# A change to a kernel

A Trainium2 kernel in raw Bass. Each change is traced through the code before it is run; then its result is given, and at the end why.

## The inputs

From the reference program:

~~~python
D_MODEL = 1024
BATCH = 1
SEQ = 1024
DEPTH = 2
DEC_BATCH = 8
DEC_SEQ = 1
PAST_LEN = 1024
PAGE_SIZE = 128
N_A_LAYERS = DEPTH // 2
N_B_LAYERS = DEPTH - N_A_LAYERS
D_RNN = D_MODEL
LRU_HEADS = 8
LRU_BLOCK = D_RNN // LRU_HEADS
LRU_CONV_W = 4
LRU_C = 8.0
N_HEADS = 16
HEAD_DIM = 64
N_KV_HEADS = 4
GROUP = N_HEADS // N_KV_HEADS
Q_WIDTH = N_HEADS * HEAD_DIM
L_CMP = 32
D_CMP = 16
CMP_HIDDEN = 128
L_SEL = 64
TOP_N = 8
WINDOW = 512
Q_BLOCK = 128
ROT_DIM = HEAD_DIM // 4
ROPE_THETA = 500000.0
N_KV_SLOTS = 4
D_FF = 3 * D_MODEL
FFN_CONV_W = 3
N_MOD = 6
EPS = 1e-6
NEG_INF = -1e30
FORCED_SCORE = 1e6
kernel_name = 'hawk_nsa_yoco_decode_step'
~~~

The reference program's inputs, by name, type and shape:

~~~text
x_prompt: float32 [1, 1024, 1024]
x_sample: float32 [8, 1, 1024]
c_prompt: float32 [1, 1024]
c_sample: float32 [8, 1024]
cache_nsa_kv: float32 [80, 128, 4, 4, 64]
page_table: int32 [8, 8]
state_nsa_win: float32 [8, 512, 2, 4, 64]
state_lru_h: float32 [1, 8, 1024]
state_lru_conv: float32 [1, 8, 3, 1024]
state_ffn_conv: float32 [2, 8, 2, 6144]
w_mod: float32 [2, 1024, 6144]
b_mod: float32 [2, 6144]
g_norm: float32 [2, 4, 1024]
w_lru_in: float32 [1, 1024, 2048]
b_lru_in: float32 [1, 2048]
w_lru_conv: float32 [1, 4, 1024]
b_lru_conv: float32 [1, 1024]
w_lru_gate: float32 [1, 2, 8, 128, 128]
b_lru_gate: float32 [1, 2, 1024]
lru_lambda: float32 [1, 1024]
w_lru_out: float32 [1, 1024, 1024]
g_kv: float32 [1024]
w_mod_kv: float32 [1024, 2048]
b_mod_kv: float32 [2048]
w_kv: float32 [1024, 1536]
pe_cmp: float32 [2, 32, 64]
w_cmp1: float32 [2, 2048, 128]
b_cmp1: float32 [2, 128]
w_cmp2: float32 [2, 128, 64]
w_nsa_qg: float32 [1, 1024, 1072]
w_nsa_out: float32 [1, 1024, 1024]
w_ffn_in: float32 [2, 1024, 6144]
w_ffn_conv: float32 [2, 3, 6144]
b_ffn_conv: float32 [2, 6144]
w_ffn_out: float32 [2, 3072, 1024]
~~~

## The kernel

This version passes the check below. Parts that the changes do not touch are left out, as marked.

~~~python
import numpy as np
import concourse.bass as bass
from concourse import mybir
F32 = mybir.dt.float32
F32R = mybir.dt.float32r
I32 = mybir.dt.int32
ALU = mybir.AluOpType
ACT = mybir.ActivationFunctionType
AXX = mybir.AxisListType.X
ds = bass.ds
P = 128
D = 1024
# ... lines 13 to 64 left out
def build(nc, a, o):
# ... lines 66 to 86 left out
    rms = sb("rms", [P, TOK])
    spots["cos"] = at[0]
    cosT = sb("cosT", [P, TOK])
    sinT = sb("sinT", [P, TOK])
    ts = sb("ts", [P, KT, NS])
    misc = sb("misc", [P, 8])
    deps, zero, one = misc[:, 0:1], misc[:, 1:2], misc[:, 2:3]
    ones = one.broadcast_to([P, P])
    mark, dmark, pmark = misc[0:1, 3:4], misc[0:1, 4:5], misc[0:1, 5:6]
    k_new = sb("k_new", [P, 2, 2, NS])
    spots["v_new"] = at[0]
    v_new = sb("v_new", [NS, 2, 256])
    csil = sb("csil", [P, 96], offset=spots["v_new"])
    fold = sb("fold", [P, NC], offset=spots["v_new"] + 384)
    mt = sb("mt", [P, 2, TOK], offset=spots["cos"])[:, :, 0:NPR]
    mr = sb("mr", [P, 2, P], offset=spots["v_new"] + 512)
    sp2 = sb("sp2", [P, KT], offset=spots["v_new"] + 1536)
    sp2n = sb("sp2n", [P, KT], offset=spots["v_new"] + 1568)
    lhalf = sb("lhalf", [P, 1], offset=spots["v_new"] + 1600)
    rst = sb("rst", [P, KT + 1], offset=spots["v_new"] + 1664)
    assert at[0] <= 229368, at[0]
    def view(name, region, shape, dt=F32, at_byte=0):
        assert at_byte + 4 * int(np.prod(shape[1:])) <= REG * 5
        return sb(name, shape, dt, offset=reg[region] + at_byte)
    def pack(names, region):
        out, off = {}, 0
        for n, shape, dt in names:
            out[n] = view(n, region, shape, dt, off)
            off += (4 * int(np.prod(shape[1:])) + 31) // 32 * 32
        assert off <= REG, off
        return out
    X = view("X", 4, [P, KT, TOK])
    HA = [view("hA_hi", 1, [P, KT, TOK], F32R), view("hA_lo", 2, [P, KT, TOK], F32R)]
    SS = [view("s_hi", 0, [P, KT, TOK], F32R), view("s_lo", 3, [P, KT, TOK], F32R)]
    HB = [view("hB_hi", 2, [P, KT, WIDE], F32R), view("hB_lo", 3, [P, KT, WIDE], F32R)]
    OS = [view("o_lo", 2, [P, KT, TOK], F32R), view("o_hi", 3, [P, KT, TOK], F32R)]
    XQ = view("xq", 4, [P, KT * TOK + 16])
    QR = XQ[:, 0:KT * TOK].rearrange("p (k t) -> p k t", t=TOK)
    Y = view("gelu_y", 3, [P, KT, TOK])
    O1 = view("O1", 1, [P, KT, TOK])
    O0 = view("O0", 0, [P, KT, TOK])
    G = [view("g_hi", 1, [P, PAIRS, TOK], F32R), view("g_lo", 1, [P, PAIRS, TOK], F32R, REG // 2)]
    mw = [view(f"mw{i}", 1 + i // 2, [P, 4, 1024], F32, i % 2 * 16384) for i in range(4)]
    mrow = view("mrow", 3, [P, 4, 512])
    cT = view("cT", 3, [P, KT * NC], F32, 8192)
    def norm_bufs(region):
        return pack([(f"{n}_{region}", [P, TOK], F32) for n in ("sq0", "sq1", "t0", "t1", "h0", "h1")], region)
    NB = {r: norm_bufs(r) for r in (0, 1, 2)}
    WX = [(view(f"wx_hi{r}", r, [P, 1024], F32R, 16640), view(f"wx_lo{r}", r, [P, 1024], F32R, 20736)) for r in range(2)]
    F = pack([("ua", [P, WIDE + 2], F32), ("ub", [P, WIDE + 2], F32), ("wsum", [P, 48], F32), ("bq", [P, 2], F32), ("za", [P, TOK], F32), ("zb", [P, TOK], F32),
              ("gel", [P, TOK], F32), ("g32", [P, TOK], F32), ("fst", [P, 48, 2, NS], F32),
              ("fsc", [P, 48, NS], F32), ("utail", [P, 48, 10], F32)], 4)
    L = pack([("lu", [P, TOK + 3], F32), ("uc", [P, TOK], F32), ("hs", [P, TOK], F32), ("tr", [P, TOK], F32),
              ("ti", [P, TOK], F32), ("lq", [P, TOK], F32), ("am", [P, TOK], F32), ("gw", [P, 256], F32),
              ("lst", [P, KT, 3, NS], F32), ("lh0", [P, KT, NS], F32), ("lsc", [P, KT, NS], F32),
              ("ltail", [P, KT, 11], F32), ("hlast", [P, KT, NC], F32)], 4)
    def kvbuf(name, shape, dt, off):
        return view(name, 0, shape, dt, off)
    K2 = [kvbuf("k2_k", [P, 8, 4, 64], F32, 0), kvbuf("k2_v", [P, 8, 4, 64], F32, 8192)]
    KH = [kvbuf("k_sel", [P, 2, NPR], F32, 16384), kvbuf("k_win", [P, 2, NPR], F32, 24576)]
    VT = [kvbuf("v_sel", [P, QT, 256], F32, 49152), kvbuf("v_win", [P, QT, 256], F32, 57344)]
    kb = [kvbuf(f"kb{i}", [P, WIDE], F32, 33024 + 4192 * i) for i in range(2)]
    kx = kvbuf("kx", [P, WIDE], F32, 33024 + 2 * 4192)
    perm = kvbuf("perm", [P, P], F32, 65536)
    aw = [wbase]
    def awbuf(name, shape, dt=F32):
        ap = sb(name, shape, dt, offset=aw[0])
        aw[0] += (4 * int(np.prod(shape[1:])) + 31) // 32 * 32
        assert aw[0] <= wbase + 24576
        return ap
    selm = awbuf("selm", [P, 4, QT, 16])
    gtok = awbuf("gtok", [P, QT, 48])
    gsmp = awbuf("gsmp", [NS, 48])
    wmask = awbuf("wmask", [P, 640])
    pt = [awbuf(f"pt{i}", [P, 2, 512]) for i in range(2)]
    mt2 = [view("mt2_even", 3, [P, 2, NPR]), view("mt2_odd", 3, [P, 2, NPR], F32, 8192)]
    qpk, qsw = kvbuf("qpk", [P, TOK], F32, 33024), kvbuf("qsw", [P, TOK], F32, 33024 + 4192)
    mr2 = kvbuf("mr2", [P, 2, P], F32, 41216)
    csil2, fold2 = kvbuf("csil2", [P, 96], F32, 46016), kvbuf("fold2", [P, NC], F32, 46400)
    nmx, psm = awbuf("nmx", [P, 16, 2]), awbuf("psm", [P, 16, 2])
    RING = 32
    ring = [kvbuf(f"ring{h}", [P, RING * P], F32, 32768 * h) for h in range(2)]
    pbuf = [kvbuf(f"pbuf{i}", [P, NPR], F32, 4096 * i) for i in range(2)]
    C = pack([("w1k", [P, 16, P], F32), ("w1v", [P, 16, P], F32), ("w2", [P, 2, 64], F32), ("pe", [P, 64], F32),
              ("hid", [P, 2, 4, 64], F32), ("kc", [P, 2, 2, 64], F32), ("vc", [P, 2, P], F32),
              ("cadd", [P, QT, 64], F32), ("cmul", [P, QT, 64], F32), ("m1", [P, QT, 16], F32), ("m2", [P, QT, 16], F32),
              ("im0", [P, 2, 64], F32), ("im", [P, 2, 2, 4, 16], F32), ("top", [P, 8, 8], F32), ("im2", [P, 2, 4, 16], F32), ("imt", [P, 2, 2, 64], F32),
              ("cm", [P, 8], F32), ("cs", [P, 8], F32), ("ct", [P, 4, P], F32)], 3)
    C["b1c"] = misc[:, 6:8]
    OC = view("oc", 2, [P, KT, TOK])
    vall = view("vall", 0, [P, NS, PAGES, 256])
    sbuf_s = [view(f"pages{i}", 3 + i, [P, PAGES, 768]) for i in range(2)]
    skw = [view(f"kwin{i}", 3 + i, [P, 2, 512], F32, 24576) for i in range(2)]
    vwin = view("vwin", 3, [P, NS, 4, 256])
    pT = view("pT", 4, [P, 13, P])
    pnT = view("pnT", 4, [NS, 2, P], F32, 13 * 512)
    s_s = view("s_s", 4, [P, 1025], F32, 28672)
    wo_raw = view("wo_raw", 4, [P, 1024], F32, 8192)
    WO = (view("wo_hi", 4, [P, 1024], F32R, 12288), view("wo_lo", 4, [P, 1024], F32R, 16384))
    spot = [at[0]]
    at[0] = wbase + 24576
    def run_of(start, limit, items):
        off = start
        out = []
        for n, shape, dt in items:
            out.append(sb(n, shape, dt, offset=off))
            off += (4 * int(np.prod(shape[1:])) + 31) // 32 * 32
        assert off <= limit, (off, limit)
        return out
    (sw1k, sw2, sE, kcs, s_c, s_hm, s_smp, sg48, sgate, snm, ssum, sim_, stop_, sim2, ssel, pnew, ptab) = run_of(
        spots["rms"], spots["rms"] + 3 * 4128,
        [("sw1k", [P, 16, P], F32), ("sw2", [P, 2, 64], F32), ("sE", [NS, P], F32), ("kcs", [P, 2, 63], F32), ("s_c", [P, 64], F32),
         ("s_hm", [P, 16], F32), ("s_smp", [P, NS], F32), ("sg48", [P, 3, 16], F32), ("sgate", [P, 3], F32), ("snm", [P, 3], F32),
         ("ssum", [P, 3], F32), ("sim_", [P, 17], F32), ("stop_", [P, 8], F32), ("sim2", [P, 17], F32), ("ssel", [P, 17], F32),
         ("pnew", [P, 2, NS], F32), ("ptab", [1, NS * PAGES], I32)])
    aw0 = wbase
    vcs, qp0, qp1 = run_of(aw0 + 3776, aw0 + 16384, [("vcs", [P, NS, 256], F32), ("qpad0", [P, NS, 2, 32], F32),
                                                     ("qpad1", [P, NS, 2, 32], F32)])
    sw1v = sb("sw1v", [P, 16, P], offset=aw0 + 16384)
    qpad = [qp0, qp1]
    shid = sb("shid", [P, 2, 4, 64], offset=aw0)
    s_w = sb("s_w", [P, 513], offset=aw0 + 3776 + 2 * 8192)
    PA = nc.alloc_psum_tensor("PA", [P, NCH, 512], F32).ap()
    PB = nc.alloc_psum_tensor("PB", [P, NCH, 512], F32).ap()
    PC = nc.alloc_psum_tensor("PC", [P, 512], F32).ap()
    PD = nc.alloc_psum_tensor("PD", [P, 512], F32).ap()
    PS = [PA, PB]
    S = {}
    def sem(n):
        if n not in S:
            S[n] = nc.alloc_semaphore(n)
        return S[n]
    q_dram = [nc.dram_tensor(f"q_dram{i}", [2 * P, TOK], F32, kind="Internal").ap() for i in range(3)]
    x_dram = nc.dram_tensor("x_dram", [P, KT * TOK], F32, kind="Internal").ap()
    block = nc.Block()
    block.__enter__()
    def mcol(slot, c):
        return modT[:, PLACE[slot] * KT + c, 0:1]
    def mrows(slot):
        return modT[:, PLACE[slot] * KT:(PLACE[slot] + 1) * KT, :]
    def msamp(slot):
        return modT[:, PLACE[slot] * KT:(PLACE[slot] + 1) * KT, 1:NC]
    def rows_of(pe, landed, bank, cs=csil, tiles=mt, loaded="mt_in"):
        pe.wait_ge(sem(loaded), landed)
        for k in range(KT):
            q = 32 * (k % 4)
            mm = pe.matmul(bank[q:q + 32, 0:2 * P].rearrange("p (e n) -> p e n", n=P), cs[:, NC * k:NC * k + 32],
                           tiles[:, :, k * P:(k + 1) * P], start=(k < 4), stop=(k >= 4), skip_group_check=True)
        mm.then_inc(sem("md_rows"), 1)
    def fold_of(pe, evicted, out, rows=mr, f=fold):
        pe.wait_ge(sem("md_ev"), evicted)
        for e in range(2):
            mm = pe.matmul(out[:, e * NC:(e + 1) * NC], rows[:, e, :], f, start=True, stop=True, skip_group_check=True)
        mm.then_inc(sem("md_fold"), 1)
    def ffn_mod(pe, c, p):
        n = c * PAIRS + (p + 12)
        pe.wait_ge(sem("md_ev"), n)
# ... lines 244 to 252 left out
        after(act, sem("md_fold"), p)
        act.activation(rows, bank[:, 0:2 * P].rearrange("p (e n) -> p e n", n=P), ACT.Copy).then_inc(sem("md_ev"), 1)
# ... lines 255 to 258 left out
        dve.wait_ge(sem("md_fold"), folded)
# ... lines 260 to 703 left out
        dve.scalar_tensor_tensor(HB[1][:, k, 0:NPR], X[:, k, 0:NPR], mcol(scale, k), HB[0][:, k, 0:NPR].bitcast(F32),
                                 ALU.mult, ALU.subtract).then_inc(sem("h_ready"), 1)
    def lo_rows(dve, hn, n, scale):
        root = NB[NREG[n]][f"t0_{NREG[n]}"][:, 0:256]
        for k in range(KT):
            lo_row(dve, hn, scale, k)
            if k == 3:
                dve.wait_ge(sem("sqrt_done"), n + 1)
                dve.reciprocal(root, root)
                dve.reciprocal(rms[:, NPR:TOK], rms[:, NPR:TOK]).then_inc(sem("rms_inverted"), 1)
        dve.drain()
    def hi_row(act, scale, k):
        act.activation(HB[0][:, k, 0:NPR], X[:, k, 0:NPR], ACT.Identity, scale=mcol(scale, k)).then_inc(sem("hi_done"), 1)
    def q_hi(act, first, last):
        for k in range(first, last):
            if k < KT - 1:
                act.wait_ge(sem("hb_free"), k + 1)
            else:
                act.wait_ge(sem("tile_done"), KV_DONE + 12)
            hi_row(act, 7, k)
    def norm_act(act, n, x_done, scale):
        r = NREG[n]
        root = NB[r][f"t0_{r}"][:, 0:256]
        for k in range(KT):
            act.wait_ge(sem("x_ready"), x_done + k + 1)
            hi_row(act, scale, k)
            if k >= 2:
                act.wait_ge(sem("sq_used"), 4 * n + k - 1)
            act.activation(NB[r][f"sq{k % 2}_{r}"][:, 0:NPR], X[:, k, 0:NPR], ACT.Square).then_inc(sem("sq_ready"), 1)
        act.wait_ge(sem("part_sums"), n // 2)
        act.activation(root, PC[:, 0:256], ACT.Sqrt, bias=deps)
        act.activation(rms[:, NPR:TOK], PD[:, 0:NS], ACT.Sqrt, bias=deps).then_inc(sem("sqrt_done"), 1)
        act.wait_ge(sem("rms_spread2"), n // 2)
        act.activation(rms[:, 0:512], PC, ACT.Copy)
        act.activation(rms[:, 512:1024], PD, ACT.Copy).then_inc(sem("rms_out"), 1)
    Q_EV, Q_DONE = 84, 132
    def q_pe(pe, tile):
        for n in range(2, 9):
            pe.wait_ge(sem("w_split"), T_Q + n + 1)
            pe.wait_ge(sem("ev_act"), Q_EV + n - 1)
            tile(None, n % 2, n % 2, HB, width=CW, freed="q_free" if n == 8 else None)
    def gates_pe(pe):
        pe.wait_ge(sem("gate_tanh"), 1)
        for i in range(QT):
            mm = pe.transpose(PC[:, i * 48:(i + 1) * 48], rms[0:48, i * P:(i + 1) * P], ident[0:48, 0:48])
        pe.transpose(PD[0:NS, 0:48], rms[0:48, NPR:TOK], ident[0:48, 0:48]).then_inc(sem("gt_done"), 1)
    def q_rows(n):
        return XQ[:, n * TOK:n * TOK + WIDE] if n < 8 else kx
    def q_act(act):
        act.wait_ge(sem("x_spill"), 128)
        for n in range(9):
            act.wait_ge(sem("tile_done"), Q_DONE + n + 1)
            after(act, sem("q_scaled"), n)
            act.activation(c3(q_rows(n)), PS[n % 2][:, :, 0:CW], ACT.Copy).then_inc(sem("ev_act"), 1)
            if n == 6:
                turned_out(act, 0)
        act.wait_ge(sem("q_scaled"), 9)
        act.activation(rms, kx[:, 0:TOK], ACT.Tanh, scale=0.5).then_inc(sem("gate_tanh"), 1)
        act.wait_ge(sem("cmp_mm"), 1)
        act.activation(flat(C["ct"])[:, 0:2 * P], PC[:, 0:2 * P], ACT.Copy).then_inc(sem("cmp_hidden"), 1)
    def q_dve(dve):
        for n in range(9):
            q = q_rows(n)
            dve.wait_ge(sem("ev_act"), Q_EV + n + 1)
            dve.tensor_tensor(q[:, 0:TOK], q[:, 0:TOK], rms, ALU.mult)
            dve.drain()
            dve.tensor_scalar(q[:, 0:NPR], q[:, 0:NPR], q[:, TOK:TOK + 1], None, ALU.add)
            dve.tensor_tensor(q[:, NPR:TOK], q[:, NPR:TOK], q[:, TOK + 1:TOK + NC], ALU.add).then_inc(sem("q_scaled"), 1)
            if n == 5:
                for step in range(3):
                    rotate_dve(dve, step, 0)
        dve.drain()
        dve.tensor_copy(ts, QR[:, :, NPR:TOK]).then_inc(sem("ts_kept"), 1)
        dve.memset(flat(C["kc"]), 0.0)
# ... lines 778 to 789 stand in the diff
            mm = pe.matmul(out[:, :, 1:65] if m < 8 else out[:, :, 0:64], C["w1k" if kv == 0 else "w1v"][:, m, :],
                           K2[kv][:, m % 8, :, :], start=(m == 0), stop=(m == 15), skip_group_check=True)
        return mm
    def hidden(ps):
        return ps[:, 0:260].rearrange("p (g c) -> p g c", c=65)[:, :, 1:64]
    def seen(i):
        return 8 * i + 8
    def blocks(ap, i):
        return ap.rearrange("p (h n) -> p h n", n=64)[:, :, 0:seen(i)]
    IDLE_C = (4, 0, 0, 0, 12, 3, 0, 2, 8, 0, 0, 0, 12, 3, 2, 2)
    def stage_c_pe(pe):
        pe.wait_ge(sem("aux_used"), 24)
        pe.wait_ge(sem("cmp_in"), 16 * 4)
        for kv in range(2):
            for m in range(16):
                q = 32 * (m % 4)
                mm = pe.matmul(PC[q:q + 32, kv * P:(kv + 1) * P], C["pe"][:, 16 * kv + m:16 * kv + m + 32],
                               C["w1k" if kv == 0 else "w1v"][:, m, :], start=(m < 4), stop=(m >= 12), skip_group_check=True)
        mm.then_inc(sem("cmp_mm"), 1)
        pe.wait_ge(sem("ev_act"), Q_EV + 8)
        compress_pe(pe, 0, 0, 16).then_inc(sem("cmp_mm"), 1)
        pe.wait_ge(sem("cmp_hidden"), 1)
        for kv in range(2):
            mm = pe.matmul(PD[:, 64 + kv:65 + kv], flat(C["ct"])[:, kv * P:(kv + 1) * P], fold2[:, 0:1], start=True, stop=True,
                           skip_group_check=True)
        mm.then_inc(sem("cmp_mm"), 1)
        compress_pe(pe, 1, 0, 8)
        pe.wait_ge(sem("cmp_ready"), 1)
        gates_pe(pe)
        pe.wait_ge(sem("ev_act"), Q_EV + 9)
        pe.wait_ge(sem("cmp_hidden"), 2)
        for half in range(2):
            mm = pe.matmul(PA[64 * half:64 * half + 64, 0, 0:126], C["w2"][:, 0, :],
                           C["hid"][:, 0, half:4:2, 0:63], start=True, stop=True)
        mm.then_inc(sem("cmp_mm"), 1)
        compress_pe(pe, 1, 8, 12)
        pe.wait_ge(sem("cmp_ready"), 2)
        def scores(u):
            t, i = u // QT, u % QT
            if u >= 2:
                pe.wait_ge(sem("sc_read"), u - 1)
            for r in range(4):
                mm = pe.matmul(blocks(PA[:, u % 2, r * P:(r + 1) * P], i), QR[:, t * 4 + r, i * P:(i + 1) * P],
                               C["kc"][:, t, :, 0:seen(i)], start=(r == 0), stop=True, skip_group_check=True)
            mm.then_inc(sem("sc_done"), 1)
        scores(0)
        scores(1)
        compress_pe(pe, 1, 12, 16).then_inc(sem("cmp_mm"), 1)
        pe.wait_ge(sem("gates_ready"), 1)
        pe.wait_ge(sem("cmp_hidden"), 3)
        for half in range(2):
            for t in range(2):
                mm = pe.matmul(PB[64 * half:64 * half + 63, 2, t * 64:(t + 1) * 64], C["hid"][:, 1, 2 * t + half, 0:63],
                               C["w2"][:, 1, :], start=True, stop=True, skip_group_check=True)
        mm.then_inc(sem("cmp_mm"), 1)
        for u in range(16):
            t = u // QT
            if u + 2 < 16:
                scores(u + 2)
            if u >= 2:
                pe.wait_ge(sem("oc_done"), u - 1)
            warm(pe, PCD[u % 2], IDLE_C[u])
            pe.wait_ge(sem("pg_ready"), u + 1)
            if u >= 2:
                pe.wait_ge(sem("ct_ready"), u - 1)
            for r in range(4):
                mm = pe.transpose(PB[:, u % 2, r * P:(r + 1) * P], pbuf[u % 2][:, 512 + r * P:512 + (r + 1) * P], ident)
            mm.then_inc(sem("ctr_done"), 1)
            pe.wait_ge(sem("md_ev"), 32 + u)
            rows_of(pe, 16 * (u // 2 + 1), PA[:, 2, :], csil2, mt2[u % 2], f"mt2_in{u % 2}")
            if u >= 1:
                if u % 4 == 1:
                    pe.wait_ge(sem("md_add"), 14 + u // 4)
                n = 2 * ((u - 1) % 4) * NC
                fold_of(pe, 32 + u, PB[:, 2, n:n + 2 * NC], mr2, fold2)
            pe.wait_ge(sem("ct_ready"), u + 1)
            if u == 0:
                pe.wait_ge(sem("cmp_ready"), 3)
            pe.matmul(PCD[u % 2], C["vc"][:, t, :], flat(C["ct"]), start=True, stop=True).then_inc(sem("oc_mm"), 1)
        fold_of(pe, 48, PB[:, 2, 6 * NC:8 * NC], mr2, fold2)
    def stage_c_act(act):
        act.activation(mark, deps[0:1, :], ACT.Gelu_apprx_tanh)
        act.wait_ge(sem("cmp_mm"), 2)
# ... lines 873 to 879 stand in the diff
        act.activation(mark, deps[0:1, :], ACT.Exp)
        def exps(u):
            sc = blocks(pbuf[u % 2][:, 0:512], u % QT)
            act.wait_ge(sem("cs_ready"), u + 1)
            act.activation(sc, sc, ACT.Exp, scale=SCALE).then_inc(sem("ce_ready"), 1)
        exps(0)
        for u in range(16):
            t, i = u // QT, u % QT
            if u + 1 < 16:
                exps(u + 1)
            act.wait_ge(sem("ctr_done"), u + 1)
            after(act, sem("oc_mm"), u)
            act.activation(flat(C["ct"]), PB[:, u % 2, :], ACT.Copy).then_inc(sem("ct_ready"), 1)
            row_out(act, 32 + u, PA[:, 2, :], mr2)
# ... lines 894 to 899 stand in the diff
                turned_back(act, 1)
    def select_blocks(dve, im, out, top, im2, n, rows=P):
        for h in range(n):
            dve.max(top[0:rows, h, :], im[0:rows, h, :])
        dve.drain()
        for h in range(n):
            dve.match_replace(im2[0:rows, h, :], top[0:rows, h, :], im[0:rows, h, :], TAKEN)
        dve.drain()
        return dve.tensor_scalar(out, im2[0:rows], TAKEN, NEG, ALU.not_equal, ALU.mult)
    def rank_four(dve, t, i):
        im = C["im"][:, i // 4]
        four = [C[m][:, i:i + 4, :].unsqueeze(1).broadcast_to([P, 2, 4, 16]) for m in ("m1", "m2")]
        dve.tensor_tensor(im, im, four[0], ALU.mult)
        dve.drain()
        dve.tensor_tensor(im, im, four[1], ALU.add)
        dve.drain()
        for h in range(2):
            for n in range(4):
                dve.max(C["top"][:, 4 * h + n, :], im[:, h, n, :])
        dve.drain()
    def drop_four(dve, t, i, h):
        im = C["im"][:, i // 4]
        for n in range(4):
            dve.match_replace(C["im2"][:, h, n, :], C["top"][:, 4 * h + n, :], im[:, h, n, :], TAKEN)
        dve.drain()
        if h == 1:
            dve.tensor_scalar(selm[:, 2 * t:2 * t + 2, i:i + 4, :], C["im2"], TAKEN, NEG, ALU.not_equal,
                              ALU.mult).then_inc(sem("sel_ready"), 1)
    def stage_c_dve(dve):
        dve.wait_ge(sem("cmp_mm"), 4)
        for half in range(2):
            hs = slice(64 * half, 64 * half + 64)
            cp = dve.tensor_copy(C["kc"][hs, :, half, 0:63], PA[hs, 0, 0:126].rearrange("p (t n) -> p t n", n=63))
        cp.then_inc(sem("cmp_ready"), 1)
        dve.wait_ge(sem("att_in"), 16 * 5)
        bc = lambda ap: ap.unsqueeze(1).broadcast_to([P, 8, ap.shape[1]])
        bn = lambda ap, i: ap.unsqueeze(2).broadcast_to([P, 8, seen(i)])
        dve.memset(C["im0"], 0.0)
        def masked(u):
            i = u % QT
            ps = blocks(PA[:, u % 2, :], i)
            edge = slice(max(0, 8 * i - 1), seen(i))
            dve.wait_ge(sem("sc_done"), u + 1)
            dve.tensor_tensor(ps[:, :, edge], ps[:, :, edge], bc(C["cadd"][:, i, edge]), ALU.add)
        def highest(u):
            dve.tensor_reduce(C["cm"], blocks(PA[:, u % 2, :], u % QT), AXX, ALU.max)
        def lowered(u):
            i = u % QT
            if u >= 2:
                dve.wait_ge(sem("pg_ready"), u - 1)
            dve.tensor_tensor(blocks(pbuf[u % 2][:, 0:512], i), blocks(PA[:, u % 2, :], i), bn(C["cm"], i),
                              ALU.subtract).then_inc(sem("cs_ready"), 1)
        def scores_read():
            dve.memset(dmark, 0.0).then_inc(sem("sc_read"), 1)
        masked(0)
        dve.drain()
        highest(0)
        dve.drain()
        lowered(0)
        dve.drain()
        scores_read()
        for u in range(16):
            t, i = u // QT, u % QT
            more = u + 1 < 16
            pb = pbuf[u % 2]
            s3 = blocks(pb[:, 0:512], i)
            if more:
                masked(u + 1)
            dve.wait_ge(sem("ce_ready"), u + 1)
            if i == 0:
                dve.tensor_tensor(s3, s3, bc(C["cmul"][:, i, 0:seen(i)]), ALU.mult)
                dve.drain()
            dve.tensor_reduce(C["cs"], s3, AXX, ALU.add)
            dve.drain()
            if more:
                highest(u + 1)
            if i == 0:
                dve.tensor_scalar(C["cs"], C["cs"], 1e-30, None, ALU.max)
                dve.drain()
            dve.reciprocal(C["cs"], C["cs"])
            dve.drain()
            if more:
                lowered(u + 1)
            dve.tensor_tensor(s3, s3, bn(C["cs"], i), ALU.mult).then_inc(sem("pc_done"), 1)
            dve.drain()
            if more:
                scores_read()
            if u == 0:
                dve.wait_ge(sem("cmp_mm"), 6)
                for half in range(2):
                    vs = slice(64 * half, 64 * half + 63)
                    cp = dve.tensor_copy(C["vc"][vs, :, 64 * half:64 * half + 64],
                                         PB[vs, 2, 0:128].rearrange("p (t n) -> p t n", n=64))
                cp.then_inc(sem("cmp_ready"), 1)
            by_row = pb[:, 0:512].rearrange("p (r h n) -> p r h n", r=4, h=2)[:, :, :, 0:seen(i)]
            if i >= 4:
                two = C["imt"][:, :, :, 0:seen(i)]
                dve.tensor_tensor(two, by_row[:, 0:2], by_row[:, 2:4], ALU.add)
                dve.drain()
                dve.tensor_tensor(C["im0"][:, :, 0:seen(i)], two[:, 0], two[:, 1], ALU.add)
            else:
                dve.tensor_reduce(C["im0"][:, :, 0:seen(i)], by_row.rearrange("p r h n -> p h n r"), AXX, ALU.add)
            dve.drain()
            q4 = C["im0"].rearrange("p h (j q) -> p h j q", q=4)
            im = C["im"][:, i // 4, :, i % 4, :]
            dve.tensor_reduce(im, q4, AXX, ALU.add)
# ... lines 1006 to 1011 stand in the diff
                drop_four(dve, (u - 4) // QT, (u - 4) % QT // 4 * 4, u % 4)
            if u >= 4 and u % 4 == 0:
                add_bias(dve, 56 + 2 * u, 8, PB[:, 2, 0:8 * NC], 32 + u)
                if u != 8:
                    prepare(dve, 7 + u // 4)
        add_bias(dve, 88, 8, PB[:, 2, 0:8 * NC], 48)
        prepare(dve, 11)
        dve.drain()
    def rotate_dve(dve, step, t):
        if step == 0:
            dve.wait_ge(sem("qpk_in"), 16 * (4 + 2 * t))
            dve.tensor_tensor(qpk, qpk, cosT, ALU.mult)
        elif step == 1:
            dve.tensor_tensor(qsw, qsw, sinT, ALU.mult)
        else:
            dve.tensor_tensor(qpk, qpk, qsw, ALU.add).then_inc(sem("q_turned"), 1)
        dve.drain()
    def pack_out(sp, t):
        sp.wait_ge(sem("q_scaled"), 4 * (t + 1))
        four = slice(4 * t, 4 * t + 4)
        for h in range(2):
            sp.dma_start(q_dram[0].rearrange("(n h d) c -> h d n c", h=2, d=16)[h][:, four],
                         QR[64 * h:64 * h + 16, four]).then_inc(sem("qpk_out"), 16)
            for half in range(2):
                to = q_dram[1].rearrange("(n h a d) c -> h a d n c", h=2, a=2, d=8)[h][1 - half][:, four]
                sp.dma_start(to, QR[64 * h + 8 * half:64 * h + 8 * half + 8, four]).then_inc(sem("qpk_out"), 16)
    def tables_in(sp):
        sp.wait_ge(sem("kb_rotated"), 4)
        for dst, src in ((cosT, a["cos_packed"]), (sinT, a["sin_packed"])):
            sp.dma_start(dst, src).then_inc(sem("qpk_in"), 16)
    def pack_in(sp, t):
        if t == 0:
            sp.wait_ge(sem("kb_used"), 12)
            sp.wait_ge(sem("kb_out0"), 16 * 6)
            sp.wait_ge(sem("kb_out1"), 16 * 6)
        else:
            sp.wait_ge(sem("qpk_turned0"), 16)
        sp.wait_ge(sem("qpk_out"), 16 * 6 * (t + 1))
        for i, dst in enumerate((qpk, qsw)):
            sp.dma_start(dst, q_dram[i][t * P:(t + 1) * P]).then_inc(sem("qpk_in"), 16)
    def turned_out(act, t):
        act.wait_ge(sem("q_turned"), t + 1)
        act.dma_start(q_dram[2][t * P:(t + 1) * P], qpk).then_inc(sem(f"qpk_turned{t}"), 16)
    def turned_back(act, t):
        act.wait_ge(sem(f"qpk_turned{t}"), 16)
        act.wait_ge(sem("sc_done"), 8 * (t + 1))
        act.wait_ge(sem("ts_kept"), 1)
        for h in range(2):
            act.dma_start(QR[64 * h:64 * h + 16, 4 * t:4 * t + 4, :],
                          q_dram[2][t * P:(t + 1) * P].rearrange("(n h d) c -> h d n c", h=2, d=16)[h]).then_inc(sem(f"q_back{t}"), 16)
    BLOCKS = [(r, t, i) for r in range(4) for t in range(2) for i in range(QT)]
    LAG = 5
    def branch_tiles(i, b):
        return list(range(0 if b == 0 else max(0, i - 4), i + 1))
    GROUPS, LAST_GROUP, FIRST_GROUP, UNIT_END, SLOT, EVICTED = [], [], [], [], [], []
    _pos, _owner = 0, [None] * RING
    for _j, (_r, _t, _i) in enumerate(BLOCKS):
        _tiles = []
        for _b in range(2):
            _kt = branch_tiles(_i, _b)
            if _pos + len(_kt) > RING:
                _pos = 0
            SLOT.append(_pos)
            _tiles += [(_b, _k, _pos + _n) for _n, _k in enumerate(_kt)]
            _pos += len(_kt)
            UNIT_END.append(None)
        FIRST_GROUP.append(len(GROUPS))
        for _p in range(0, len(_tiles), 4):
            _g = _tiles[_p:_p + 4]
            EVICTED.append(max([_owner[_x] + 1 for _, _, _x in _g if _owner[_x] is not None], default=0))
            for _b, _k, _x in _g:
                _owner[_x] = len(GROUPS)
                UNIT_END[2 * _j + _b] = len(GROUPS)
            GROUPS.append((_j, _g))
        LAST_GROUP.append(len(GROUPS) - 1)
    NG = len(GROUPS)
# ... lines 1088 to 1098 left out
    def att_pe(pe):
# ... lines 1100 to 1110 left out
                for half in range(2):
                    hs = slice(64 * half, 64 * half + 64)
                    mm = pe.matmul(PS[half][:, g % 2, n * P:(n + w) * P], QR[hs, r + 4 * t, i * P:(i + 1) * P],
                                   KH[b][hs, t, k * P:(k + w) * P], start=True, stop=True, skip_group_check=True)
            mm.then_inc(sem("s_done"), 1)
        def transposes(g):
            j, tiles = GROUPS[g]
            pe.wait_ge(sem("p_ready"), 2 * (2 * j + tiles[-1][0]) + 2)
            after(pe, sem("pt0_ready"), g)
            after(pe, sem("pt_even_ready"), (g + 1) // 2)
            after(pe, sem("pt_odd_ready"), g // 2)
            for half in range(2):
                for n, (b, k, x) in enumerate(tiles):
                    for e in range(2):
                        q = slice(64 * e, 64 * e + 64)
                        c = half * 256 + n * 64
                        mm = pe.transpose(PCD[e][:, c:c + 64], ring[half][q, x * P:(x + 1) * P], ident[q, q])
                        if half == 1 and n == len(tiles) - 1:
                            mm.then_inc(sem(f"t{e}_done"), 1)
        def values(g):
            j, tiles = GROUPS[g]
            r, t, i = BLOCKS[j]
            if g == FIRST_GROUP[j]:
                after(pe, sem("oc_added"), j - 1)
            pe.wait_ge(sem("pt0_ready"), g + 1)
            pe.wait_ge(sem("pt_odd_ready" if g % 2 else "pt_even_ready"), g // 2 + 1)
            for n, (b, k, x) in enumerate(tiles):
                for half in range(2):
                    mm = pe.matmul(PS[j % 2][64 * half:64 * half + 64, 2, 0:P],
                                   VT[b][:, k, t * P + 64 * half:t * P + 64 * half + 64],
                                   pt[g % 2][:, half, n * P:(n + 1) * P], start=(b == 0 and k == 0),
                                   stop=(b == 1 and k == i), skip_group_check=True)
            mm.then_inc(sem("pv_done"), 1)
        for s in range(NG + LAG + 1):
            if 0 <= s - LAG < NG:
                transposes(s - LAG)
            if s < NG:
                scores(s)
            if 0 <= s - LAG - 1:
                values(s - LAG - 1)
    def half_rows(g, e):
        n = len(GROUPS[g][1])
        to = pt[g % 2][:, :, 0:n * P].rearrange("p h (n q) -> p h n q", q=P)[:, :, :, 64 * e:64 * e + 64]
        return to, PCD[e].rearrange("p (h n q) -> p h n q", h=2, q=64)[:, :, 0:n, :]
    def att_act(act):
        def copy_out(g):
            act.wait_ge(sem("t0_done"), g + 1)
            after(act, sem("pv_done"), g - 1)
            to, of = half_rows(g, 0)
            act.activation(to, of, ACT.Copy).then_inc(sem("pt0_ready"), 1)
            if g % 2:
                act.wait_ge(sem("t1_done"), g + 1)
                to, of = half_rows(g, 1)
                act.activation(to, of, ACT.Copy).then_inc(sem("pt_odd_ready"), 1)
        def exps(u):
            n = len(branch_tiles(BLOCKS[u // 2][2], u % 2)) * P
            for half in range(2):
                act.wait_ge(sem("max_done"), 2 * UNIT_END[u] + half + 1)
                p = ring[half][:, SLOT[u] * P:SLOT[u] * P + n]
                act.activation(p, p, ACT.Exp, bias=nmx[:, u % 16, half:half + 1], scale=-1.0,
                               accum_out=psm[:, u % 16, half:half + 1]).then_inc(sem("exp_done"), 1)
        for s in range(NG + LAG):
            if 0 <= s - LAG:
                copy_out(s - LAG)
            for u in range(NU):
                if UNIT_END[u] == s - 1:
                    exps(u)
        act.drain()
    def att_dve(dve):
        def maxima(g):
            j, tiles = GROUPS[g]
            r, t, i = BLOCKS[j]
            dve.wait_ge(sem("s_done"), g + 1)
            for half in range(2):
# ... lines 1185 to 1191 stand in the diff
                    first = 3e38 if k == branch_tiles(i, b)[0] else nm
                    if b == 0 and k < i:
                        v3 = lambda ap: ap.rearrange("p (j k) -> p j k", k=64)
                        m = selm[:, 2 * t + half, i, 2 * k:2 * (k + w)].unsqueeze(2).broadcast_to([P, 2 * w, 64])
                        mx = dve.tensor_tensor_reduce(v3(pb), v3(ps), m, -SCALE, first, ALU.add, ALU.min, nm)
                    else:
                        c0 = 640 - (i + 1 - k) * P
                        mx = dve.tensor_tensor_reduce(pb, ps, wmask[:, c0:c0 + w * P], -SCALE, first, ALU.add, ALU.min, nm)
                    dve.drain()
                mx.then_inc(sem("max_done"), 1)
        def copy_out(g):
            dve.wait_ge(sem("t1_done"), g + 1)
            after(dve, sem("pv_done"), g - 1)
            to, of = half_rows(g, 1)
            dve.tensor_copy(to, of).then_inc(sem("pt_even_ready"), 1)
        def add(j):
            r, t, i = BLOCKS[j]
            dve.wait_ge(sem("pv_done"), LAST_GROUP[j] + 1)
# ... lines 1210 to 1215 stand in the diff
                    dve.reciprocal(psm[:, u % 16, :], psm[:, u % 16, :]).then_inc(sem("sum_inverted"), 1)
            if s == 10:
# ... lines 1218 to 1225 stand in the diff
                maxima(s)
        dve.drain()
    def stage_c_pool(pool):
        for u in range(16):
            t, i = u // QT, u % QT
            pb = pbuf[u % 2]
            pool.wait_ge(sem("pc_done"), u + 1)
            if u >= 2:
                pool.wait_ge(sem("ctr_done"), u - 1)
            if i < 2:
                pool.memset(pb[:, 512:1024], 0.0)
                pool.drain()
            pool.tensor_tensor(blocks(pb[:, 512:1024], i), blocks(pb[:, 0:512], i),
                               gtok[:, i, t * 8:t * 8 + 8].unsqueeze(2).broadcast_to([P, 8, seen(i)]), ALU.mult).then_inc(sem("pg_ready"), 1)
    def att_pool(pool):
        for u in range(NU):
            r, t, i = BLOCKS[u // 2]
            b = u % 2
            n = len(branch_tiles(i, b)) * P
            pool.wait_ge(sem("sum_inverted"), u + 1)
            pool.tensor_tensor(pmark, zero[0:1], zero[0:1], ALU.add)
            for half in range(2):
                gate = 16 + (2 * b + t) * 8 + 2 * r + half
                p = ring[half][:, SLOT[u] * P:SLOT[u] * P + n]
                pool.tensor_scalar(p, p, gtok[:, i, gate:gate + 1], psm[:, u % 16, half:half + 1],
                                   ALU.mult, ALU.mult).then_inc(sem("p_ready"), 1)
            pool.drain()
    SR = NS * 16
    PG = 768
    FILL = (PAGES + 1) * 16
    def new_rows(pe, s, b, out, rhs_of):
        q = s // 2
        for t in range(2):
            mm = pe.matmul(out, qpad[b][:, s, t, :], rhs_of(t), start=(s % 2 == 0 and t == 0), stop=(s % 2 == 1 and t == 1),
                           skip_group_check=True)
        return mm
    def turned(q, c):
        return (q + c + 1) % 4
    def smp_pe(pe):
        pe.wait_ge(sem("oc_added"), 64)
        pe.wait_ge(sem("smp_in"), 16 * 7)
        def rows(bank, c0, n, s):
            q = 32 * (s // 2)
            return bank[q:q + 32, c0:c0 + n]
        def key_rows():
            pe.wait_ge(sem("qpad_ready"), 2)
            for q in range(0, NS, 2):
                for b in range(2):
                    for s in (q, q + 1):
                        new_rows(pe, s, 1, rows(PA[:, 2, :], b, 1, s), lambda t: k_new[:, b, t, s:s + 1])
        for s in range(NS + 1):
            if s < NS:
                big = sbuf_s[s % 2]
                pe.wait_ge(sem(f"page_in{s % 2}"), FILL * (s // 2 + 1))
                if s:
                    pe.wait_ge(sem("shid_ready"), s)
                out = [PB[:, 1 + kv, 0:260].rearrange("p (g c) -> p g c", c=65) for kv in range(2)]
                for kv in range(2):
                    for m in range(16):
                        rhs = big[:, :, kv * 256 + (m % 8) * 32:kv * 256 + (m % 8) * 32 + 32].rearrange("p j (g b) -> p j g b", b=8)
                        dst = out[kv][:, :, 1:65] if m < 8 else out[kv][:, :, 0:64]
                        mm = pe.matmul(dst.rearrange("p g (j b) -> p j g b", b=8), (sw1k if kv == 0 else sw1v)[:, m, :],
                                       rhs, start=(m == 0), stop=(m == 15), skip_group_check=True)
                mm.then_inc(sem("shid_done"), 1)
            if s == 0:
                key_rows()
            if s >= 1:
                pe.wait_ge(sem("shid_ready"), s)
                if s >= 2:
                    pe.wait_ge(sem("skc_ready"), s - 1)
                for half in range(2):
                    pe.matmul(PC[64 * half:64 * half + 64, 0:126], sw2[:, 0, :], shid[:, 0, half:4:2, 0:63], start=True,
                              stop=True, skip_group_check=True)
                for g in range(4):
# ... lines 1300 to 1404 left out
    def smp_dve(dve):
# ... lines 1406 to 1465 left out
        dve.memset(dmark, 0.0)
# ... lines 1467 to 1470 left out
        dve.memset(dmark, 0.0).then_inc(sem("sneg_ready"), 1)
# ... lines 1472 to 1478 left out
        dve.memset(dmark, 0.0).then_inc(sem("pT_ready"), 1)
# ... lines 1480 to 1618 left out
        sp.wait_ge(sem("md_fold"), 32)
# ... lines 1620 to 1981 left out
                pe.wait_ge(sem("md_ev"), j + 1)
# ... lines 1983 to 2016 left out
                pe.wait_ge(sem("md_ev"), KT)
# ... lines 2018 to 2046 left out
                pe.wait_ge(sem("md_ev"), 8 + n - 1)
# ... lines 2048 to 2064 left out
    def _(dve):
# ... lines 2066 to 2107 left out
        def modulate(n, src, dst, scale, shift):
# ... lines 2109 to 2114 left out
            dve.memset(dmark, 0.0).then_inc(sem("prep_done"), 1)
# ... lines 2116 to 2453 left out
~~~

## The check

Each version is built for the chip and then run in the instruction-level simulator with its race detector on. The run must end, and the outputs must be finite and agree with the reference within bounds. A version can fail by a data race, a semaphore race, a deadlock, NaN or inf, wrong values, a read of memory that it has not written, or a refusal by the build. The simulator fills memory that was never written with NaN and refuses most reads of bytes that still belong to an earlier tile.

## Change 1, to the kernel above

~~~diff
--- before.py
+++ after.py
@@ -778,12 +778,10 @@
         dve.memset(flat(C["vc"]), 0.0)
         dve.wait_ge(sem("cmp_mm"), 3)
         dve.tensor_tensor(C["b1c"], PD[:, 64:66], vec[:, VC["b_cmp1"]:VC["b_cmp1"] + 2], ALU.add).then_inc(sem("cmp_ready"), 1)
-        rotate_dve(dve, 0, 1)
-        rotate_dve(dve, 1, 1)
         dve.wait_ge(sem("gt_done"), 1)
         dve.tensor_scalar(flat(gtok), PC[:, 0:QT * 48], 0.5, 0.5, ALU.mult, ALU.add)
         dve.tensor_scalar(gsmp, PD[0:NS, 0:48], 0.5, 0.5, ALU.mult, ALU.add).then_inc(sem("gates_ready"), 1)
-        rotate_dve(dve, 2, 1)
+        dve.drain()
     def compress_pe(pe, kv, first, last):
         out = PB[:, kv, 0:260].rearrange("p (g c) -> p g c", c=65)
         for m in range(first, last):
@@ -873,7 +871,6 @@
         act.wait_ge(sem("cmp_ready"), 1)
         act.activation(C["hid"][:, 0, :, 0:63], hidden(PB[:, 0, :]), ACT.Gelu_apprx_tanh,
                        bias=C["b1c"][:, 0:1]).then_inc(sem("cmp_hidden"), 1)
-        turned_out(act, 1)
         act.wait_ge(sem("cmp_mm"), 5)
         act.activation(C["hid"][:, 1, :, 0:63], hidden(PB[:, 1, :]), ACT.Gelu_apprx_tanh,
                        bias=C["b1c"][:, 1:2]).then_inc(sem("cmp_hidden"), 1)
@@ -894,6 +891,8 @@
             act.wait_ge(sem("oc_mm"), u + 1)
             act.activation(OC[:, t * 4:t * 4 + 4, i * P:(i + 1) * P], PCD[u % 2].rearrange("p (r n) -> p r n", n=P),
                            ACT.Copy).then_inc(sem("oc_done"), 1)
+            if u == 4:
+                turned_out(act, 1)
             if u == 6:
                 turned_back(act, 0)
             if u == 13:
@@ -1006,6 +1005,8 @@
             dve.drain()
             dve.tensor_tensor(im[:, :, 1:16], im[:, :, 1:16], q4[:, :, 0:15, 3], ALU.add)
             dve.drain()
+            if 1 <= u <= 3:
+                rotate_dve(dve, u - 1, 1)
             if u in (3, 7, 11):
                 rank_four(dve, t, i - 3)
             if u % 4 < 2 and u >= 4:
@@ -1185,7 +1186,7 @@
                 if half == 0:
                     after(dve, sem("t0_done"), EVICTED[g])
                     after(dve, sem("t1_done"), EVICTED[g])
-                dve.memset(dmark, 0.0)
+                    dve.memset(dmark, 0.0)
                 for b, k, x, n, w in runs(g, True):
                     ps, pb = PS[half][:, g % 2, n * P:(n + w) * P], ring[half][:, x * P:(x + w) * P]
                     nm = nmx[:, (2 * j + b) % 16, half:half + 1]
@@ -1210,6 +1211,8 @@
             dst = OC[:, r + 4 * t, i * P:(i + 1) * P]
             dve.tensor_tensor(dst, dst, PS[j % 2][:, 2, 0:P], ALU.add).then_inc(sem("oc_added"), 1)
         for s in range(NG + LAG + 2):
+            if 0 <= s - LAG < NG and (s - LAG) % 2 == 0:
+                copy_out(s - LAG)
             for u in range(NU):
                 if UNIT_END[u] == s - 2:
                     dve.wait_ge(sem("exp_done"), 2 * (u + 1))
@@ -1218,8 +1221,6 @@
                 rank_four(dve, 1, 4)
             if s in (12, 14):
                 drop_four(dve, 1, 4, (s - 12) // 2)
-            if 0 <= s - LAG < NG and (s - LAG) % 2 == 0:
-                copy_out(s - LAG)
             if s - LAG - 2 in LAST_GROUP:
                 add(LAST_GROUP.index(s - LAG - 2))
             if s < NG:
~~~

### Trace

1. Hunks in order.
 - q_dve: the three `rotate_dve(..., 1)` calls leave the tail and a `dve.drain()` is added. This touches qpk, qsw, `qpk_in` and `q_turned`.
 - stage_c_act: `turned_out(act, 1)` moves from before the second gelu to u == 4.
 - stage_c_dve: rotation steps 0, 1, 2 for t=1 run at u = 1, 2, 3.
 - att_dve maxima: the `dmark` memset runs only for half 0.
 - att_dve loop: `copy_out(s - LAG)` moves ahead of the reciprocals. It touches `t1_done`, `pv_done` and `pt_even_ready`.

2. Tail of q_dve: are the gates still complete before later use? The tensor_scalar writes to gtok and gsmp remain, `gates_ready` still comes from the second, and the new drain follows. The first drain that rotation used to supply is replaced. Nothing is lost there.

3. Semaphore counts for `q_turned`. t=0 gives 1 at n == 5 in q_dve; t=1 gives 2 at u=3 through step 2. ACT waits for 2 at its own u == 4. Does DVE u=3 need anything ACT issues after that point? It needs `ce_ready` 4, from `exps(3)`, issued in ACT's trip u=2. DVE's `lowered(4)` needs `pg_ready` 3, which comes from Pool and needs `ctr_done` 1. ACT has passed these by u=4, so no cycle appears. `turned_back(act, 1)` at u == 13 needs `qpk_turned1` and `sc_done` 16, both fed by earlier or independent work. PE's `scores(15)` is issued at u=13 before that trip's waits and needs `sc_read` 14, from DVE u=12. That holds.

4. Lifetimes of qpk and qsw now reach into the stage C loop, so their bytes matter. `rms` to `sinT` are three arrays of 4128 bytes, as `spots["rms"] + 3 * 4128` shows, so TOK = 1032. In region 0, qpk is 33024..37152. qsw starts at 33024 + 4192 = 37216 and ends at 41344. `mr2 = kvbuf("mr2", [P, 2, P], F32, 41216)` covers 41216..42240. The overlap is 41216..41344, 128 bytes: qsw columns 1000..1031 and mr2[:, 0, 0:32]. The other neighbours are clear: pbuf occupies 0..8192, and csil2 starts at 46016.

5. Who writes mr2, and when? In stage_c_act every trip has `row_out(act, 32 + u, PA[:, 2, :], mr2)`, whose visible body waits on `md_fold` and does the Copy into `rows` with `md_ev`. PE reads mr2 in `fold_of(pe, 32 + u, PB[:, 2, n:n + 2 * NC], mr2, fold2)` one trip later.

6. Did the old order separate the two? Old step 2 stood before stage_c_dve on the DVE queue. ACT's first row_out follows its wait `ctr_done` 1, which needs `pg_ready` 1, which needs `pc_done` 1 from DVE, issued after the drained step 2. So the alias was closed by that chain.

7. New order, by hand. u=0: ACT writes mr2 for row 32 after `ctr_done` 1. The `pc_done` 1 it depends on no longer implies that the t=1 `qpk_in` DMA has landed: that wait, 16 * 6, is only in DVE's u=1 step 0. So the DMA write of qsw and ACT's first mr2 write have no printed order.
 DVE u=2, step 1: `tensor_tensor(qsw, qsw, sinT)` reads and writes all 1032 columns. Its last relevant ACT wait is `ce_ready` 3, from `exps(2)`, which ACT issues in trip 1 before row_out(33). So row_out(33) is later than that increment. Row_out(33) itself waits on `ctr_done` 2, from `pc_done` 2 in DVE u=1, and on PE's fold of row 32. None implies DVE's u=2 multiply. The multiply therefore has no order against row_out(33), nor against PE's fold reads of mr2 in trips 1 and 2. Does a DVE drain help? It only empties DVE's own pipe.

8. Step 2 at u=3 reads the same qsw tail, against row_out(34). Independently of timing, row_out(32) precedes `exps(2)` on ACT, so if the DMA landed earlier, the swapped rows of columns 1000..1031 hold mod rows and would be finite but wrong. The access is also unsynchronised, and both damages go together.

9. Attention hunks. Half 0 retains the memset after its waits, and half 1 follows on the same queue after drained work. For copy_out, group g = s-5 needs p_ready of its last unit. That unit ends by group g+1, so its reciprocal was issued at s = g+3, two trips earlier. No new cycle.

10. Weighing: the certain fault is the 128-byte alias of qsw with mr2 during stage C, among DVE, ACT and PE, with no ordering wait. On a chip wrong values would likely follow too, but the race is met first under the detector. The forecast is a data race.

Verdict before the run: it fails with a data race (chance of passing: 3 in 100).

### Result

The version failed with a data race.

~~~text
RaceCondition: Single-core race (core 0)
READ(qsw_159) without proper synchronization with prior op WRITE(mr2_160) which is Activation instruction #425, but this READ is only synchronized with Activation instructions through #423.
Prior Instruction I-4866 : ACT Activation wait:S[md_fold]>=33 out=[dt.float32@mr2_160_set:[[256, 128], [1, 256]]] in=[dt.float32@PA_set+1024:[[1536, 128], [1, 256]], 0, 1, 0] func=ActivationFunctionType.Copy  update:S[md_ev]++1
Current Instruction I-29412 : DVE TensorTensor out=[dt.float32@qsw_159_set:[[1032, 128], [1, 1032]]] in=[dt.float32@qsw_159_set:[[1032, 128], [1, 1032]], dt.float32@sinT_60_set:[[1032, 128], [1, 1032]]] op=AluOpType.mult 
~~~

## Trying a fix

Steps 4 and 7 already found this: instruction #425 is the ACT copy of row 33 into mr2 (waiting on `md_fold` 33), and I-29412 is rotation step 1 of DVE's trip u=2 reading qsw, whose tail shares bytes 41216..41344 with mr2. The repair tried here ends that sharing.

~~~diff
--- before.py
+++ after.py
@@ -162,5 +162,5 @@
     mt2 = [view("mt2_even", 3, [P, 2, NPR]), view("mt2_odd", 3, [P, 2, NPR], F32, 8192)]
     qpk, qsw = kvbuf("qpk", [P, TOK], F32, 33024), kvbuf("qsw", [P, TOK], F32, 33024 + 4192)
-    mr2 = kvbuf("mr2", [P, 2, P], F32, 41216)
+    mr2 = kvbuf("mr2", [P, 2, P], F32, 46592)
     csil2, fold2 = kvbuf("csil2", [P, 96], F32, 46016), kvbuf("fold2", [P, NC], F32, 46400)
     nmx, psm = awbuf("nmx", [P, 16, 2]), awbuf("psm", [P, 16, 2])
~~~

At 46592..47616 mr2 lies past fold2, which ends at 46436, and below v_win's neighbour v_sel at 49152, so qsw shares no byte with it. Ring 1 covers the new place too, but DVE waits for `md_fold` 48 before attention. The risk is in lines left out: earlier users of those bytes, and sample loads that may overwrite cosT or sinT, now read until u=2. A hidden second race there is the main doubt. Chance of passing: 77 in 100.

The patched version passed the check.

The pass confirms that separate bytes for `mr2` remove the reported race, and that no second race shows in the simulator; the patched version was not run on a chip. The patch cures the fault, adds no wait and gives up no part of the change. The forecast's wait for `md_fold` 48 rests on the left-out head of `add_bias`. Starting both `qpk` and `qsw` 128 bytes lower would also separate them from `mr2`. The attention hunks were not tested alone.

## Why change 1 failed

Two tiles may share bytes only while every write to the shared bytes through one tile is ordered against the other tile's reads and writes of them, and replaces no value that is still to be read. The rule comes from the code's offsets and waits.

Before the change, the `pc_done` 1 chain behind ACT's first `row_out` put every rotation step ahead of it.

A chip would likely be harmed (not run): `row_out(act, 32, ...)` precedes `exps(2)` on ACT, whose queue the Trainium skill calls strict FIFO, so mod rows can replace rotary data.

The trace in hindsight. Steps 4 and 7 hold and decide the case. Step 6's account of the old protection also holds, though the callers that join `q_dve` to `stage_c_dve` are left out.

Step 2 has a slip: "The first drain that rotation used to supply is replaced" should name the third, since the old code had one drain per rotation step and the new one stands where step 2's stood.

The runs do not settle step 8's finite wrong values: the failing run printed only the DVE and ACT pair. The patched version separates those bytes as well. Step 9's reciprocal timing recounts correctly.

To carry over. When work on a scratch tile placed by explicit byte offset is moved later, add up its end against each neighbour's start, and check that the waits which kept an overlapping neighbour's first write after its last use still do so.
